# A change to a kernel

A Trainium2 kernel in raw Bass. Each change is traced through the code before it is run; then its result is given, and at the end why.

## The inputs

From the reference program:

~~~python
D_MODEL = 1024
BATCH = 1
SEQ = 512
DEPTH = 1
N_MEM = 256
CONV_CH = D_MODEL
CONV_WIDTH = 31
N_HEADS = 8
HEAD_DIM = D_MODEL // N_HEADS
ATTN_W = N_HEADS * HEAD_DIM
IDX_HEADS = 8
IDX_DIM = 64
TOPK_MAX = 256
Q_BLOCK = 128
X_HEADS = 4
X_HEAD_DIM = 128
X_W = X_HEADS * X_HEAD_DIM
D_FF = 4 * D_MODEL
EPS = 1e-6
IN_SIZES = (CONV_CH, CONV_CH, ATTN_W, ATTN_W, ATTN_W, IDX_HEADS * IDX_DIM, IDX_DIM, IDX_HEADS, D_MODEL, D_MODEL)
IN_WIDTH = sum(IN_SIZES)
ML_HEADS = 4
ML_QK = 64
ML_V = 128
ML_CONV = 4
ML_CHUNK = 64
MLA_HEADS = 8
MLA_NOPE = 64
MLA_ROPE = 32
MLA_V = 64
MLA_Q_RANK = 256
MLA_KV_RANK = 128
ROPE_THETA = 10000.0
D_FF_2 = 4 * D_MODEL
ML_WIDTH = ML_HEADS * ML_V
MLA_WIDTH = MLA_HEADS * MLA_V
MIX_WIDTH = ML_WIDTH + MLA_WIDTH
QK_COLS = 2 * ML_HEADS * ML_QK
GATE_COLS = 2 * ML_HEADS
IN_WIDTH_2 = QK_COLS + 2 * ML_WIDTH + GATE_COLS + MLA_Q_RANK + MLA_KV_RANK + MLA_ROPE
_drawn_inputs = setup_inputs
def setup_inputs(seed=0):
    out = dict(first_inputs(seed))
    for name, value in second_inputs(seed + 1).items():
        if name != "x":
            out[name + "_2"] = value
    return out
def setup_inputs(seed=0):
    import zlib
    import numpy as np
    out = dict(_drawn_inputs(seed))
    spreads = {}
    factors = {'norm_mix_g': 3.359,
     'b_gate': 8.0,
     'conv_ln_g': 5.128,
     'conv_ln_b': 5.342,
     'norm_x_g': 8.0,
     'norm_mem_g': 8.0,
     'conv_b_2': 15.195,
     'q_norm_2': 7.379,
     'kv_norm_2': 2.695,
     'norm_ffn_g': 4.187,
     'ml_head_norm_2': 7.511}
    for name, (base, spread) in spreads.items():
        noise = np.random.default_rng([zlib.crc32(name.encode()), seed]).standard_normal(out[name].shape)
        drawn = base * np.exp(spread * noise) if base else spread * noise
        out[name] = jnp.asarray(drawn.astype(out[name].dtype))
    for name, factor in factors.items():
        out[name] = (out[name] * factor).astype(out[name].dtype)
    return out
~~~

## The kernel

This version passes the check below. Parts that the changes do not touch are left out, as marked.

~~~python
from contextlib import ExitStack
import numpy as np
import concourse.bass as bass
from concourse import mybir
ALU = mybir.AluOpType
ACT = mybir.ActivationFunctionType
AX = mybir.AxisListType
F32 = mybir.dt.float32
F32R = mybir.dt.float32r
I32 = mybir.dt.int32
P = 128
D = 1024
# ... lines 13 to 25 left out
ML_HEADS = 4
# ... lines 27 to 67 left out
RING = 4
# ... lines 69 to 82 left out
STAGES = [("V", 8), ("KI", 1), ("QI", 4), ("MK", 4), ("MV", 4), ("C", 16), ("G", 13), ("ATT", 16),
          ("GL", 3), ("AO", 8), ("CO", 8), ("MX", 8), ("QX", 4), ("OX", 4), ("FF1", 40), ("CQ", 2), ("CKV", 1),
          ("KR", 1), ("QK", 4), ("UQ", 2), ("UKV", 1), ("OA", 1), ("VM", 4), ("OM", 3), ("WO", 8), ("FF2", 32)]
CH = {}
_n = 0
for _name, _count in STAGES:
    CH[_name] = _n
    _n += _count
CHUNKS = _n
OUTS = [("V", 8), ("KI", 1), ("QI", 4), ("MK", 4), ("MV", 2), ("C", 16), ("G", 13), ("ATT", 16),
        ("GL", 3), ("AO", 8), ("CO", 8), ("MX", 8), ("QX", 4), ("OX", 8), ("FF1", 40), ("CQ", 2), ("CKV", 1),
        ("KR", 1), ("QK", 4), ("UQ", 8), ("UKV", 8), ("OA", 1), ("VM", 4), ("OM", 3), ("WO", 11), ("FF2", 32)]
# ... lines 95 to 128 left out
    CON[_name] = _n
    _n += _count
NCONST = _n
EPS_COL, INV_COL, SIGN_COL, ONE_COL = 0, 1, 2, 3
TWO_PI = float(2 * np.pi)
PI_SAFE = float(np.nextafter(np.float32(np.pi), np.float32(0)))
PI_HI = 6.28125
PI_MID = float(np.float32(np.floor((TWO_PI - PI_HI) * 2.0 ** 21) / 2.0 ** 21))
PI_LO = float(np.float32(TWO_PI - PI_HI - PI_MID))
ROUND = 12582912.0
SEMAPHORES = """
angles centred cn_hi_done cn_ready cn_scaled conv_done convact_ready cq_squared f_sq floors_done
gains_ready gate_step gated gates_done gates_late gates_turned gcols_done hg_hi hg_ready ki_split kr_moved
kv_keys_done kv_odd kv_values_done late_landed ln_added ln_hi ln_inv ln_root ln_scaled ln_silu ln_squared ln_sum
logits_ready mem_added mem_scaled mem_squared mix_added mix_hi mix_ready ml_conv ml_decay ml_den ml_diag
ml_floor ml_gated ml_hi ml_inv ml_mrow ml_ones ml_out ml_ready ml_root ml_s ml_sT ml_saved ml_scaled ml_sq
ml_turned ml_var o_gated o_hi o_ready ox_first pT_copied pT_ready p_inv p_ready p_scaled
pad_zeroed post_added post_first post_scaled post_summed pv_done q_moved q_roped q_zeroed qi_split
# ... lines 147 to 153 stand in the diff
BESIDE = [3, 3, 2, 4, 4, 4, 4, 3, 3, 2, 0, 2, 2, 2, 1, 1, 2, 1, 2, 1, 1, 1, 2, 1, 2, 1, 1, 1]
BESIDE_DONE = {2: 0, 4: 1, 6: 2, 9: 3, 15: 4, 21: 5, 27: 6}
BESIDE_BANK = 7
CONV_AT = {0: 0, 4: 1}
SILU_AT = {4: (0, 2), 14: (1, 3)}
TWICE_AT = {5: 0, 16: 1}
Q_ZERO_AT = {3: 0, 12: 1}
KEYS_AT = {0: (1,), 4: (2, 3), 8: (4, 5), 10: (6, 7)}
GATES_AT = 1
ROOT_SEED = float(0x5F3759DF)
ROOT_STEPS = 3
LATE_CASTS = 17
def turned_at(h):
    return 10 + (h < ML_HEADS - 1)
EARLY_GATES = 13
CONV_LATE = 2
CONV_EARLY = KB - CONV_LATE
# ... lines 171 to 176 left out
def program(nc, stream, xT, memT, cols_in, consts_in, pos_in, out):
    with ExitStack() as ctx:
# ... lines 179 to 225 left out
        mcol = at("mcol", [P, 4, TB], small0 + 2720)
# ... lines 227 to 289 left out
        posi = at("posi", [P, T], G0 + 4096, I32)
# ... lines 291 to 346 left out
        sems = {n: sem(n) for n in SEMAPHORES.split()}
# ... lines 348 to 389 left out
        def _(sp):
            sp.dma_start(w_raw[:, 0, 0:T], stream[0][:, 0:T]).then_inc(sems["first_w"], 16)
            sp.dma_start(x_raw[:, 0, :], xT[:, 0, :]).then_inc(sems["first_x"], 16)
# ... lines 393 to 404 left out
            def left(s, g, which):
                q = HALVES[0] * s + g
                for name, last in zip(LEFT, (M1, M5, M4, M2)):
                    if name not in which:
                        continue
                    if g > 0:
                        sp.wait_ge(sems["dn_done"], done_before(s, g - 1) + 2 * (last + 1))
# ... lines 412 to 424 left out
            def rows_back(head, turned):
                rows = p_parts[head].rearrange("(g i) (h n) -> h i g n", g=RING, h=RING)
                for h in range(RING):
                    sp.dma_start(turned[PART * h:PART * h + PART, :, :, :].rearrange("i g k j -> i g (k j)"), rows[h]
                                 ).then_inc(sems["p_landed"], 16)
            def parts_out(G):
                sp.wait_ge(sems["pT_ready"], 4 * G + 4)
                sp.dma_start(p_parts[G], d_parts[parts_at(G)][:, :, :, :].rearrange("p g k j -> p (g k j)")
                             ).then_inc(sems["p_stored"], 16)
            def parts_back(G):
                sp.wait_ge(sems["p_stored"], 16 * (G + 1))
# ... lines 436 to 467 left out
            for c in range(CH["FF1"] + UPS[0] + 4, CH["OA"] + 5):
                ring(c)
            def latent_out(h, done, k):
                sp.wait_ge(sems["pT_ready"], 4 * (MLA_G + h) + done)
                sp.wait_ge(sems["p_stored"], 16 * (HEADS + 2 * h + done - 3))
                sp.dma_start(p_parts[HEADS + h].rearrange("p (g k j) -> p g k j", g=RING, k=TRIANGLE)[:, :, k, :],
                             l_parts[:, :, k, :]).then_inc(sems["p_stored"], 16)
            def latent_back(h):
                sp.wait_ge(sems["p_stored"], 16 * (HEADS + 2 * h + 2))
# ... lines 477 to 481 left out
            rings_at = {6: CH["OA"] + 5, 7: CH["OA"] + 6, 10: CH["OA"] + 7, 12: CH["WO"], 15: CH["WO"] + 1,
# ... lines 483 to 499 left out
            def residual_out(j):
                sp.wait_ge(sems["pT_ready"], TURNED_BEFORE + j + 1)
                if j > 0:
                    sp.wait_ge(sems["p_stored"], 16 * (STORED_BEFORE + j))
                sp.dma_start(r_parts[j], r_turned[:, j % 2, :]).then_inc(sems["p_stored"], 16)
            def residual_back(tb):
                sp.wait_ge(sems["p_stored"], 16 * (STORED_BEFORE + KB))
                for g in range(RING):
                    block = slice((RING * tb + g) * PART, (RING * tb + g + 1) * PART)
                    sp.dma_start(res_tok[PART * g:PART * g + PART, tb, :].rearrange("i (b n) -> i b n", n=PART),
                                 r_parts.rearrange("j (a i) t -> i (j a) t", i=PART)[:, :, block]
                                 ).then_inc(sems["p_landed"], 16)
# ... lines 512 to 521 left out
            sp.wait_ge(sems["dn_done"], done_before(1, HALVES[1] - 1) + 2 * (M7 + 1))
            sp.dma_start(gain_row[:, :], stream[CHUNKS + 4 * (sum(HALVES) + 1)]).then_inc(sems["late_landed"], 16)
            for tb in range(TB):
                for h in range(2):
                    sp.wait_ge(sems["y_written"], 2 * tb + h + 1)
# ... lines 527 to 529 left out
        def _(pool):
            nc.gpsimd.memset(warm[:, :], 0.0).then_inc(sems["pad_zeroed"], 1)
            nc.gpsimd.memset(conv_in[:, :, 0:PAD], 0.0).then_inc(sems["pad_zeroed"], 1)
            def remainder(c, j):
                pool.wait_ge(w_hi_done, c + 1)
                nc.gpsimd.tensor_tensor(w_lo[:, j, :], w_raw[:, j, :], w_hi[:, j, :].bitcast(F32),
                                        ALU.subtract).then_inc(w_lo_done, 1)
            def late_rest(s, g):
                q = HALVES[0] * s + g
                pool.wait_ge(sems["b_ready"], b_at(s, 4 * g + 2, 5))
                pool.wait_ge(sems["dn_sum"], 4 * q + 4)
                if g > 0:
                    pool.wait_ge(sems["apart_lo"], APART + PRODUCTS * q + SLOT["S2"] + 1)
                for name in ("L22", "L12", "S4") if g > 0 else ("S2", "L22", "L12", "S4"):
                    n = SLOT[name]
                    pool.wait_ge(sems["apart_hi"], APART + PRODUCTS * q + n + 1)
                    nc.gpsimd.tensor_tensor(dn_rest[:, n, :], dn_raw[:, n, :], dn_top[n].bitcast(F32), ALU.subtract
                                            ).then_inc(sems["apart_lo"], 1)
# ... lines 548 to 554 left out
            pool.wait_ge(sems["apart_hi"], 1)
            first_remainder(0, sems["apart_lo"])
# ... lines 557 to 559 left out
            with pool.Fori(1, CH["FF1"] // RING) as i:
                for j in range(RING):
                    remainder(RING * i + j, j)
            for c in range(CH["FF1"] // RING * RING, CH["FF1"] + 3):
                remainder(c, c % RING)
            for g in range(HALVES[0]):
                late_rest(0, g)
                if g == 0:
                    pool.wait_ge(w_lo_done, CH["FF1"] + 4)
                for c in range(CH["FF1"] + 4 * (g + 1), CH["FF1"] + 4 * (g + 2)):
                    remainder(c, c % RING)
            for c in range(CH["FF1"] + UPS[0] + 4, CH["CQ"] // RING * RING):
                remainder(c, c % RING)
            pool.wait_ge(sems["pv_done"], 4 * MLA_G)
            pool.wait_ge(w_lo_done, CH["CQ"] // RING * RING)
            nc.gpsimd.memset(qh[spare, :, :], 0.0).then_inc(sems["qk_rows_zeroed"], 1)
            pool.wait_ge(sems["qk_rows_zeroed"], 1)
            for c in range(CH["CQ"] // RING * RING, CH["OA"]):
                remainder(c, c % RING)
            pool.wait_ge(sems["cn_ready"], 3)
# ... lines 580 to 585 stand in the diff
                pool.wait_ge(sems["rstd_ready"], 8)
                pool.wait_ge(sems["s_ready"], 4 * MLA_G + unit + 1)
                for i in steps:
                    j = i % KB
                    if i < KB:
                        gain = col("norm_final_g", j).to_broadcast([P, T])
                        nc.gpsimd.tensor_tensor(res[:, j, :], res[:, j, :], gain, ALU.mult).then_inc(sems["x2_gained"], 1)
                    else:
                        pool.wait_ge(sems["x2_gained"], j + 1)
                        nc.gpsimd.tensor_tensor(res[:, j, :], res[:, j, :], rstd[:, :], ALU.mult
                                                ).then_inc(sems["x2_done"], 1)
            def ml_lo(h):
                pool.wait_ge(sems["ml_hi"], h + 1)
                if h == 1:
                    pool.wait_ge(sems["rope_done"], MLA_HEADS)
                nc.gpsimd.tensor_tensor(mix_lo[h], hml[:, h % 2, :], mix_hi[h].bitcast(F32), ALU.subtract
                                        ).then_inc(sems["ml_ready"], 1)
            residual_steps = {15: (0, 1), 16: (2, 3), 17: (4, 5), 18: (6, 7), 23: (8, 9), 24: (10, 11), 25: (12, 13),
                              26: (14, 15)}
# ... lines 605 to 610 stand in the diff
                second_residual(unit, residual_steps[unit])
# ... lines 612 to 617 stand in the diff
            remainder(CH["WO"], 0)
# ... lines 619 to 624 stand in the diff
            ml_lo(2)
            pool.wait_ge(sems["ml_var"], ML_HEADS)
            remainder(CH["WO"] + 3, 3)
            ml_lo(3)
            with pool.Fori(mix + 1, last) as i:
                for j in range(RING):
                    remainder(RING * i + j, j)
            def post_add(h, j):
                t = slice(h * HT, h * HT + HT)
                pool.wait_ge(sems["post_scaled"], KB * h + j + 1)
                pool.wait_ge(sems["x2_done"], KB)
                nc.gpsimd.tensor_tensor(res[:, j, t], res[:, j, t], mixed[:, j, t], ALU.add
                                        ).then_inc(sems["post_added"], 1)
            remainder(CH["FF2"], 0)
            for j in range(1, KB):
                post_add(0, j)
            pool.wait_ge(w_lo_done, CH["FF2"] + 3)
            remainder(CH["FF2"] + 3, 3)
# ... lines 643 to 646 left out
            remainder(CH["FF2"] + 6, 2)
            remainder(CH["FF2"] + 7, 3)
            late_rest(1, 1)
            for g in range(2, HALVES[1]):
                for c in range(CH["FF2"] + 4 * g, CH["FF2"] + 4 * g + 4):
                    remainder(c, c % RING)
                late_rest(1, g)
            for c in range(CH["FF2"] + UPS[1], CHUNKS):
                remainder(c, c % RING)
            for i, name in enumerate(LEFT):
                n = SLOT[name]
                pool.wait_ge(sems["apart_hi"], APART + PRODUCTS * sum(HALVES) + i + 1)
                nc.gpsimd.tensor_tensor(dn_rest[:, n, :], dn_raw[:, n, :], dn_top[n].bitcast(F32), ALU.subtract
                                        ).then_inc(sems["apart_lo"], 1)
        @block.tensor
        def _(pe):
# ... lines 663 to 719 left out
            def stat(n, bank, parts, width=T):
                for k, (s, v, part) in enumerate(parts):
                    if s is not None:
                        pe.wait_ge(s, v)
                    m = mm(ps[bank][:, 0:width], ones, part, k == 0, k == len(parts) - 1)
                m.then_inc(sems["stat_ready"], 1)
            def token_scales(squares, src, n, part=None, last=None):
                if part in (None, 0):
# ... lines 728 to 736 left out
                if part in (None, 1):
# ... lines 738 to 781 left out
            def x_scales(part, when):
                def beside(t, b):
                    if (t, b) == when:
                        if part == 0:
                            pe.wait_ge(consts_landed, 16)
                        token_scales((sems["squares_added"], KB - 1), x_sq[:, 0, :], 1, part)
                return beside
            def first_values():
                for kk in range(2):
                    w = slice(kk * T, (kk + 1) * T)
                    pe.wait_ge(w_hi_done if kk else sems["apart_hi"], 1)
# ... lines 793 to 795 left out
                    pe.wait_ge(w_lo_done if kk else sems["apart_lo"], 1)
# ... lines 797 to 806 left out
            token_major(CH["V"], O["V"], TB, xu_hi, xu_lo, sems["start_ready"], 0, x_scales(0, (3, 2)), first=1)
            token_major(CH["V"] + 4, O["V"] + 4, TB, xu_hi, xu_lo, beside=x_scales(1, (0, 0)))
            stage("KI", 1, a_hi, a_lo, T, sems["start_ready"], KB)
            for j in range(4):
                if j == 3:
# ... lines 812 to 815 left out
                    m.then_inc(sems["wi_turned"], 1)
# ... lines 817 to 828 left out
            def mem_keys(j, part):
                c, o = CH["MK"] + j, O["MK"] + j
                ks = (range(0, 3), range(3, 6), range(6, 8))[part]
# ... lines 832 to 890 left out
            def dsa_values(G):
                pe.wait_ge(sems["p_landed"], 16 * RING * (G + 1))
# ... lines 893 to 970 left out
            def ff_up(s, j, ks=range(KB), ready=None, base=0):
                c, o = ff_chunk_at(s, j), ff_out_at(s, j)
                g = j // 4
                if g > 0 and ks[0] == 0 and up_bank(s, j) < RING:
                    pe.wait_ge(sems["dn_evac"], evac_before(s, min(g, HALVES[s]) - 1) + 2 * (M4 + 1))
                chunk(c, c % RING, o if up_bank(s, j) < RING else None, up_bank(s, j), a_hi, a_lo, T, ready, base, ks=ks)
            def product(s, g, n, x, banks):
                q = HALVES[0] * s + g
                pe.wait_ge(sems["apart_lo"], APART + PRODUCTS * q + n + 1)
                for h in range(2):
# ... lines 981 to 988 left out
                    m.then_inc(sems["dn_done"], 1)
            def ff_down(s, g, norm=None):
                last, evac = 4 * g + 2, evac_before(s, g)
                if g > 0:
                    pe.wait_ge(sems["dn_evac"], evac_before(s, g - 1) + 2 * (M2 + 1))
                pe.wait_ge(sems["b_ready"], b_at(s, last, 1))
                product(s, g, M1, E1, (4, 5))
                if g > 0:
                    pe.wait_ge(sems["dn_evac"], evac)
# ... lines 998 to 1002 left out
                pe.wait_ge(sems["b_ready"], b_at(s, last, 2))
                product(s, g, M5, T1, (6, 7))
                pe.wait_ge(sems["b_ready"], b_at(s, last, 3))
                product(s, g, M7, T3, (0, 1))
                pe.wait_ge(sems["b_ready"], b_at(s, last, 4))
# ... lines 1008 to 1010 left out
                pe.wait_ge(sems["dn_evac"], evac + 2 * (M7 + 1))
                product(s, g, M4, T4, (0, 1))
                pe.wait_ge(sems["dn_evac"], evac + 2 * (M1 + 1))
                pe.wait_ge(sems["b_ready"], b_at(s, last, 5))
                product(s, g, M2, O1, (4, 5))
                pe.wait_ge(sems["dn_evac"], evac + 2 * (M5 + 1))
                product(s, g, M3, O2, (6, 7))
            def turn_block(i):
                if i == 0:
                    pe.wait_ge(sems["dn_evac"], evac_before(0, HALVES[0]) + WHOLE_STEPS)
                if i >= RING:
                    pe.wait_ge(sems["dn_evac"], added_at(i - RING))
# ... lines 1023 to 1025 left out
                m.then_inc(sems["dn_done"], 1)
            def ff_last():
# ... lines 1028 to 1032 left out
                for j in range(UPS[0] + KB, UPS[0] + 2 * KB):
                    c, o = ff_chunk_at(0, j), ff_out_at(0, j)
                    chunk(c, c % RING, o, o % RING, b_hi, b_lo, T, sems["b_ready"] if j == UPS[0] + KB else None,
# ... lines 1036 to 1067 left out
            for t in range(2):
                c = CH["UQ"] + t
                pe.wait_ge(w_lo_done, c + 1)
                for j in range(4):
# ... lines 1072 to 1079 left out
                    if j < 3:
                        m.then_inc(sems["uq_out"], 1)
# ... lines 1082 to 1107 left out
            def values_step(tb, k):
# ... lines 1109 to 1121 left out
                elif k == KB - 1:
                    m.then_inc(sems["vm_rows"], 1)
            def gate_step(j, k):
                c, o = CH["OM"] + j, O["OM"] + j
# ... lines 1126 to 1135 left out
            def ml_score(h, st):
                if 3 <= st < 3 + TB:
                    jb = st - 3
# ... lines 1139 to 1146 left out
            def ml_value(h, st):
                if 4 <= st < 4 + TB:
                    jb = st - 4
# ... lines 1150 to 1156 left out
                    part = sT[:, u % 2, 0:T - jb * P]
                    for qb in range(jb, TB):
                        m = mm(ml_block(qb, ML_V + 1), part[:, (qb - jb) * P:(qb - jb + 1) * P], v_ml[:, jb, h, :],
# ... lines 1160 to 1192 left out
            def latent_values(h):
                pe.wait_ge(sems["p_landed"], 16 * RING * (HEADS + h + 1))
# ... lines 1195 to 1201 left out
            c, o = CH["OA"], O["OA"]
            chunk(c, c % RING, o, o % RING, a_hi, a_lo, ks=range(4))
            pe.wait_ge(evac_dve, O["OA"] - DVE_FROM)
# ... lines 1205 to 1256 left out
            def wo_part(n, ks=range(KB)):
# ... lines 1258 to 1266 left out
                if ks[-1] == KB - 1:
                    m.then_inc(chunk_done if a > 0 else sems["half_done"], 1)
            def wo_sums(h):
                last = WO_HALF * (h + 1) - 1
                pe.wait_ge(sems["part_ssq"], (WO_HALF - 1) * (h + 1))
                pe.wait_ge(sems["part_sq"], last + 1)
# ... lines 1273 to 1276 left out
                m.then_inc(sems["half_sums"], 1)
# ... lines 1278 to 1321 left out
            def norm_pre_mlp():
                pe.wait_ge(sems["post_tree"], 6)
# ... lines 1324 to 1337 left out
            def end_down(n, ks=range(LAST)):
# ... lines 1339 to 1345 left out
                elif n < 2 * RING:
                    pe.wait_ge(sems["dn_evac"], evac_before(1, HALVES[1]))
                else:
                    pe.wait_ge(sems["z_done"], 2 * (n - 2 * RING) + 1)
                o = ps[n % (2 * RING)][:, 0:b - a]
                for k in ks:
                    m = SLOT[LEFT[k]]
                    if n == 0:
                        pe.wait_ge(sems["apart_lo"], APART + PRODUCTS * sum(HALVES) + k + 1)
                        pe.wait_ge(sems["b_ready"], b_before(1, HALVES[1]) + k + 1)
# ... lines 1356 to 1359 left out
                if ks[-1] == LAST - 1:
                    last.then_inc(sems["dn_done"], 1)
# ... lines 1362 to 1370 left out
        def _(act):
# ... lines 1372 to 1430 left out
            act.wait_ge(sems["first_w"], 16)
            A.copy(w_hi[:, 0, 0:T], w_raw[:, 0, 0:T]).then_inc(sems["apart_hi"], 1)
            act.wait_ge(cols_landed, 16)
            for i in range(RING):
                if i == 0:
                    act.wait_ge(sems["first_x"], 16)
# ... lines 1437 to 1624 left out
            def top(s, g, *names):
                q = HALVES[0] * s + g
                for name in names:
# ... lines 1628 to 1630 left out
                    else:
                        act.wait_ge(sems["dn_sum"], 4 * q + {"S3": 1, "S1": 2, "S2": 3, "S4": 4}[name])
                    if g > 0:
                        act.wait_ge(sems["dn_done"], done_before(s, g - 1) + 2 * (n + 1))
                    else:
                        act.wait_ge(chunk_done, CH[NAME[s]])
                    A.copy(dn_top[n], dn_raw[:, n, :]).then_inc(sems["apart_hi"], 1)
            def square_up(s, j):
# ... lines 1639 to 1645 left out
                if j >= 4:
                    act.wait_ge(sems["b_ready"], b_at(s, j - 4, 5))
                A.activation(ff_f[:, j % 4, :], ff_t[:, j % 2, :], ACT.Square).then_inc(sems["f_sq"], 1)
            def even_casts(s, j):
                f, p = 32 * s + j, j // 2 % 2
                act.wait_ge(sems["f_sq"], f + 1)
                if j >= 4:
                    act.wait_ge(sems["dn_done"], done_before(s, j // 4))
                A.copy(f7_hi[:, p, E1, :], ff_f[:, j % 4, 0:HT]).then_inc(sems["b_cast"], 1)
                act.wait_ge(sems["b_sum"], sum_at(s, j, 1))
                A.copy(f7_hi[:, p, T1, :], t1_of(p)).then_inc(sems["b_cast"], 1)
            def odd_casts(s, j):
                f, p = 32 * s + j, j // 2 % 2
                act.wait_ge(sems["b_sum"], sum_at(s, j, 2))
                A.copy(f7_hi[:, p, T3, :], comb[:, 1, :]).then_inc(sems["b_cast"], 1)
                act.wait_ge(sems["b_sum"], sum_at(s, j, 4))
                A.copy(f7_hi[:, p, T2:T4 + 1, :], comb[:, 2:4, :]).then_inc(sems["b_cast"], 1)
                act.wait_ge(sems["f_sq"], f + 1)
                A.copy(f7_hi[:, p, O1:O2 + 1, :], ff_f[:, j % 4, :].rearrange("p (h t) -> p h t", h=2)
                       ).then_inc(sems["b_cast"], 1)
# ... lines 1666 to 1678 left out
            def ff_last(last, beside):
                s = 0
                for j in range(UPS[0], UPS[0] + 2 * KB):
# ... lines 1682 to 1684 left out
                    if i < KB:
                        f = 32 * s + j
                        act.wait_ge(evac_dve, o + 1 - DVE_FROM)
                        if i >= 2:
                            act.wait_ge(sems["b_ready"], b_before(s, HALVES[0]) + i - 1)
                        A.activation(ff_f[:, i % 2, :], ff_t[:, i % 2, :], ACT.Square).then_inc(sems["f_sq"], 1)
                        act.wait_ge(sems["f_sq"], f + 1)
                        A.copy(b_hi[:, i, :], ff_f[:, i % 2, :]).then_inc(sems["b_cast"], 1)
# ... lines 1693 to 1695 left out
            def rotary(j):
                if j == 0:
                    act.wait_ge(sems["dn_done"], done_before(0, HALVES[0]))
# ... lines 1699 to 1759 left out
            def open_gate(j):
                act.wait_ge(evac_dve, (O["OA"] if j == 0 else O["OM"] + j - 1) + 1 - DVE_FROM)
# ... lines 1762 to 1766 left out
            for t in range(2):
                c, o = CH["UQ"] + t, O["UQ"] + 4 * t
                round_to(c)
                act.wait_ge(sems["uq_out"], 3 * t + 3)
# ... lines 1771 to 1782 left out
            def ml_step(h, st):
                if st == -1:
# ... lines 1785 to 1790 left out
                if 2 <= st < 2 + TB:
                    jb = st - 2
# ... lines 1793 to 1802 left out
                if st == 7:
                    act.wait_ge(sems["ml_out"], 4 * (h + 1))
                    if h >= 1:
                        act.wait_ge(sems["ml_inv"], h)
                    for qb in range(TB):
                        m = A.activation(ml_square[:, qb * P:(qb + 1) * P], ml_block(qb, ML_V), ACT.Square,
                                         accum_out=mcol[:, 2, qb:qb + 1])
                    m.then_inc(sems["ml_sq"], 1)
                if st == 8 and h == ML_HEADS - 1:
                    act.wait_ge(sems["ml_var"], h + 1)
                    A.activation(mcol[:, 3, :], mcol[:, 2, :], ACT.Sqrt).then_inc(sems["ml_root"], 1)
                if st == turned_at(h) + 1:
                    act.wait_ge(sems["ml_gated"], h + 1)
                    A.copy(mix_hi[h], hml[:, h % 2, :]).then_inc(sems["ml_hi"], 1)
            cast_at = {8: CH["VM"] + 1, 12: CH["VM"] + 2, 15: CH["VM"] + 3, 17: CH["OM"], 19: CH["OM"] + 1,
                       24: CH["OM"] + 2, 30: CH["WO"]}
            def ml_hook(n):
# ... lines 1820 to 1831 left out
                for i, j in enumerate(SILU_AT.get(n, ())):
                    act.wait_ge(sems["ml_conv"], 2 * ML_TAPS * (1 + (n > 4)))
                    if j >= 2:
                        if j == 3:
                            act.wait_ge(sems["qk_silu"], 3)
                        A.activation(k_tanh[:, :], qk_ml[:, j, :], ACT.Tanh, scale=0.5).then_inc(sems["qk_tanh"], 1)
                        continue
                    act.wait_ge(sems["q_zeroed"], 2 * (j + 1))
                    for e in range(2):
                        r = slice(ML_QK * e, ML_QK * e + ML_QK)
                        A.activation(q_ml[2 * j + e][r, :], qk_ml[r, j, :], ACT.Tanh, scale=0.5
                                     ).then_inc(sems["qk_tanh"], 1)
# ... lines 1844 to 1865 left out
            round_to(CH["OA"])
# ... lines 1867 to 1883 left out
            def wo_square(n):
# ... lines 1885 to 1888 left out
                elif n % WO_HALF == WO_HALF - 1:
                    act.wait_ge(sems["part_ssq"], (n // WO_HALF) * (WO_HALF - 1) + 1)
                A.activation(sq[:, (WO_WHOLE + n) % 2, a:b], mixed[:, j, a:b], ACT.Square).then_inc(sems["part_sq"], 1)
            def half_root(h, n, bank):
                c = slice(2 * h, 2 * h + 2)
                act.wait_ge(sems["half_sums"], n)
                A.activation(ncol[:, c], ps[bank][:, c], ACT.Sqrt, bias=eps, scale=1.0 / D
                             ).then_inc(sems["half_rooted"], 1)
# ... lines 1897 to 1906 left out
            def post_square(h, j):
                t = slice(h * HT, h * HT + HT)
                A.activation(mixed[:, j, t], res[:, j, t], ACT.Square).then_inc(sems["post_sq"], 1)
# ... lines 1910 to 1967 left out
            def end_cast(i):
                square_up(1, UPS[1] + i)
                if i == 0:
                    act.wait_ge(sems["dn_done"], done_before(1, HALVES[1]))
                act.wait_ge(sems["f_sq"], 32 + UPS[1] + i + 1)
                A.copy(end_hi[:, i, :], ff_f[:, i, :]).then_inc(sems["b_cast"], 1)
            def end_square(n):
                tb, a, b = ENDS[n]
                act.wait_ge(sems["z_done"], z_added(n))
                if n >= 2:
                    act.wait_ge(sems["z_root"], z_at(n - 2) + 1)
                if n == 0:
                    act.wait_ge(sems["rstd_ready"], 13)
                A.activation(z_sq[:, n % 2, 0:b - a], ytok[:, tb, a:b], ACT.Square, accum_out=z_sum[:, n:n + 1]
                             ).then_inc(sems["z_root"], 1)
                act.wait_ge(sems["z_root"], z_at(n) + 1)
                A.activation(z_part[:, n:n + 1], z_sum[:, n:n + 1], ACT.Sqrt if n in LAST_END else ACT.Identity,
                             scale=r4_col[:, tb:tb + 1], bias=eps if a == 0 else z_part[:, n - 1:n]
                             ).then_inc(sems["z_root"], 1)
# ... lines 1987 to 1996 left out
        def _(dve):
# ... lines 1998 to 2116 left out
            dve.wait_ge(sems["wi_turned"], 1)
            V.tensor_copy(wiT[:, :, :], ps[5][:, 0:TB * IDX_HEADS].rearrange("p (t h) -> p t h", t=TB)
                          ).then_inc(sems["wi_copied"], 1)
            split_queries(3)
            dve.wait_ge(sems["wi_copied"], 1)
# ... lines 2122 to 2135 left out
            for _ in range(TOPK // 8):
                for b in range(1, TB):
                    if steps >= 3:
                        dve.wait_ge(sems["topk_step"], steps - 2)
                    V.max(top8[:, b - 1, :], score[:, b, 0:(b + 1) * P]).then_inc(sems["topk_step"], 1)
                    steps += 1
                for b in range(1, TB):
                    dve.wait_ge(sems["topk_step"], steps - 2)
                    s = score[:, b, 0:(b + 1) * P]
                    V.match_replace(s, top8[:, b - 1, :], s, TAKEN).then_inc(sems["topk_step"], 1)
                    steps += 1
            dve.wait_ge(sems["topk_step"], steps)
# ... lines 2148 to 2248 left out
            def dsa_turn(n):
                G, qb = n // 4, n % 4
                dve.wait_ge(sems["p_scaled"], n + 1)
                if G > 1 and qb == 0:
                    dve.wait_ge(sems["p_stored"], 16 * (G - 1 if G < HEADS - 1 else G))
# ... lines 2254 to 2356 left out
            def left_sum(s, g, name):
# ... lines 2358 to 2363 left out
                if name == "S3":
                    landed("L11")
                    landed("L21")
                    if g > 0:
                        dve.wait_ge(sems["dn_done"], base + 2 * (M7 + 1))
                    ins = V.tensor_tensor(slot("S3"), slot("L11"), slot("L21"), ALU.subtract)
                elif name == "S1":
                    landed("L22")
                    dve.wait_ge(sems["dn_sum"], 4 * q + 1)
                    ins = V.tensor_tensor(slot("S1"), slot("L21"), slot("L22"), ALU.add)
                elif name == "S2":
                    if g > 0:
                        dve.wait_ge(sems["dn_done"], base + 2 * (M6 + 1))
                    dve.wait_ge(sems["dn_sum"], 4 * q + 2)
                    ins = V.tensor_tensor(slot("S2"), slot("S1"), slot("L11"), ALU.subtract)
                else:
                    landed("L12")
                    if g > 0:
                        dve.wait_ge(sems["dn_done"], base + 2 * (M3 + 1))
                    dve.wait_ge(sems["dn_sum"], 4 * q + 3)
                    ins = V.tensor_tensor(slot("S4"), slot("L12"), slot("S2"), ALU.subtract)
                ins.then_inc(sems["dn_sum"], 1)
            def early_rest(s, g, name):
                q, n = HALVES[0] * s + g, SLOT[name]
                dve.wait_ge(sems["apart_hi"], APART + PRODUCTS * q + n + 1)
                dve.wait_ge(sems["apart_lo"], APART + PRODUCTS * q + n)
                dve.wait_ge(sems["dn_sum"], 4 * q + 3)
                V.tensor_tensor(dn_rest[:, n, :], dn_raw[:, n, :], dn_top[n].bitcast(F32), ALU.subtract
                                ).then_inc(sems["apart_lo"], 1)
# ... lines 2393 to 2401 left out
            def even_block(s, j):
# ... lines 2403 to 2405 left out
                if j >= 4:
                    dve.wait_ge(sems["b_ready"], b_at(s, j - 4, 5))
                V.tensor_tensor(t1_of(p), block_f[:, HT:T], block_f[:, 0:HT], ALU.subtract
                                ).then_inc(sems["b_sum"], 1)
            def even_lo(s, j):
                p = j // 2 % 2
                dve.wait_ge(sems["b_cast"], b_at(s, j, 1))
                V.tensor_tensor(f7_lo[:, p, E1, :], ff_f[:, j % 4, 0:HT], f7_hi[:, p, E1, :].bitcast(F32), ALU.subtract
                                ).then_inc(sems["b_ready"], 1)
                dve.wait_ge(sems["b_cast"], b_at(s, j, 2))
                V.tensor_tensor(f7_lo[:, p, T1, :], t1_of(p), f7_hi[:, p, T1, :].bitcast(F32), ALU.subtract
                                ).then_inc(sems["b_ready"], 1)
            def odd_block(s, j):
# ... lines 2419 to 2421 left out
                if j >= 3:
                    dve.wait_ge(sems["b_ready"], b_at(s, j - 2, 5))
                V.tensor_tensor(comb[:, 1, :], odd_f[:, HT:T], even_f[:, HT:T], ALU.subtract).then_inc(sems["b_sum"], 1)
                V.tensor_tensor(comb[:, 2, :], odd_f[:, HT:T], t1_of(p), ALU.subtract).then_inc(sems["b_sum"], 1)
                dve.wait_ge(sems["b_sum"], sum_at(s, j, 3))
                V.tensor_tensor(comb[:, 3, :], odd_f[:, 0:HT], comb[:, 2, :], ALU.subtract).then_inc(sems["b_sum"], 1)
                dve.wait_ge(sems["b_cast"], b_at(s, j, 3))
                V.tensor_tensor(f7_lo[:, p, T3, :], comb[:, 1, :], f7_hi[:, p, T3, :].bitcast(F32), ALU.subtract
                                ).then_inc(sems["b_ready"], 1)
                dve.wait_ge(sems["b_cast"], b_at(s, j, 4))
                V.tensor_tensor(f7_lo[:, p, T2:T4 + 1, :], comb[:, 2:4, :], f7_hi[:, p, T2:T4 + 1, :].bitcast(F32),
                                ALU.subtract).then_inc(sems["b_ready"], 1)
                dve.wait_ge(sems["b_cast"], b_at(s, j, 5))
                V.tensor_tensor(f7_lo[:, p, O1:O2 + 1, :], odd_f.rearrange("p (h t) -> p h t", h=2),
                                f7_hi[:, p, O1:O2 + 1, :].bitcast(F32), ALU.subtract).then_inc(sems["b_ready"], 1)
            def take(s, g, n, dst, banks):
                for h in range(2):
                    dve.wait_ge(sems["dn_done"], done_before(s, g) + 2 * n + h + 1)
                    bank = ps[banks[h]][:, :]
                    if g == 0:
                        V.tensor_copy(dst[h], bank).then_inc(sems["dn_evac"], 1)
                    else:
                        dve.wait_ge(sems["dn_evac"], evac_before(s, g - 1) + 2 * n + h + 1)
                        V.tensor_tensor(dst[h], bank, dst[h], ALU.add).then_inc(sems["dn_evac"], 1)
# ... lines 2446 to 2451 left out
            def residual_turn(j):
                if j == 0:
                    dve.wait_ge(sems["post_added"], 2 * (KB - 1))
                if j >= 2:
                    dve.wait_ge(sems["p_stored"], 16 * (STORED_BEFORE + j - 1))
# ... lines 2457 to 2489 left out
            def ff_whole(s):
                last = evac_before(s, HALVES[s])
                top, end = slice(0, 2), slice(2, 4)
                def whole(n, dst, src):
                    dve.wait_ge(sems["dn_evac"], last + n)
                    V.tensor_tensor(dst, dst, src, ALU.add).then_inc(sems["dn_evac"], 1)
# ... lines 2496 to 2502 left out
                if s == 0:
                    V.tensor_tensor(r2[:, :], rstd[:, :], rstd[:, :], ALU.mult).then_inc(sems["dn_evac"], 1)
            def add_turned(i):
                bank = ps[4 + i % RING][:, :]
                dve.wait_ge(sems["dn_done"], done_before(0, HALVES[0]) + i + 1)
                if i == 0:
                    dve.wait_ge(sems["dn_evac"], evac_before(0, HALVES[0]) + WHOLE_STEPS + 1)
                else:
                    dve.wait_ge(sems["dn_evac"], added_at(i - 1))
                V.tensor_tensor(y_part[:, :], bank, r2[:, :], ALU.mult).then_inc(sems["dn_evac"], 1)
                dve.wait_ge(sems["dn_evac"], added_at(i) - 1)
                V.tensor_tensor(res[:, i, :], res[:, i, :], y_part[:, :], ALU.add).then_inc(sems["dn_evac"], 1)
            def ff_last(last, beside):
                for j in range(UPS[0], UPS[0] + 2 * KB):
# ... lines 2517 to 2520 left out
                    if i < KB:
# ... lines 2522 to 2526 left out
                        dve.wait_ge(sems["b_cast"], b_before(0, HALVES[0]) + i + 1)
                        V.tensor_tensor(b_lo[:, i, :], ff_f[:, i % 2, :], b_hi[:, i, :].bitcast(F32), ALU.subtract
                                        ).then_inc(sems["b_ready"], 1)
                        if i >= 3 and i < 7:
                            add_turned(2 * i - 5)
                    else:
                        if i == KB:
                            dve.wait_ge(sems["dn_evac"], added_at(KB - 1))
# ... lines 2535 to 2552 left out
            def stepwise(ins, n):
                ins.then_inc(sems["rope_step"], 1)
                dve.wait_ge(sems["rope_step"], n)
            def rotary(j):
# ... lines 2557 to 2560 left out
                if KB < j < KB + 3:
# ... lines 2562 to 2566 left out
                    for i, part in enumerate((PI_HI, PI_MID, PI_LO)):
                        stepwise(V.scalar_tensor_tensor(out=dst, in0=kq, scalar=-part, in1=src, op0=ALU.mult,
# ... lines 2569 to 2650 left out
            def chained(ins):
                ins.then_inc(sems["row_step"], 1)
                steps[0] += 1
                dve.wait_ge(sems["row_step"], steps[0])
            chained(V.memset(gt[g4, 5, :], 0.0))
            chained(V.memset(gt[:, 4, :], 0.0))
            dve.wait_ge(sems["kr_moved"], 1)
            dve.wait_ge(sems["rope_step"], 15)
            chained(V.tensor_tensor(rot[rr, 0, :], krT[rr, :], cosT[rr, :], ALU.mult))
            chained(V.tensor_tensor(rot[rr, 1, :], rot[rr, 1, :], sinT[rr, :], ALU.mult))
            chained(V.tensor_tensor(krT[rr, :], rot[rr, 0, :], rot[rr, 1, :], ALU.add))
            qk_out(2)
            dve.wait_ge(sems["gate_step"], 5)
            chained(V.tensor_scalar(gt[g4, 1, :], gt[g4, 1, :], col("b_gates_2", 1, p1=ML_HEADS), 0.0,
                                    ALU.add, ALU.min))
            chained(V.tensor_tensor(gt[g4, 1, :], gt[g4, 1, :], gt[g4, 2, :], ALU.subtract))
            qk_out(3)
            for t in range(2):
                o = O["UQ"] + 4 * t
                for i, table in enumerate((cosT, sinT)):
                    dve.wait_ge(sems["uq_out"], 3 * t + i + 1)
# ... lines 2672 to 2676 left out
                if t == 1:
                    V.tensor_copy(kh[rr, 0, :], krT[rr, :]).then_inc(sems["rope_done"], 1)
                    chained(V.tensor_tensor_scan(gt[g4, 3, :], gt[g4, 1, :], gt[g4, 5, :], 0.0, ALU.add, ALU.add))
# ... lines 2680 to 2693 left out
            def beside_out(i):
                bank = ps[BESIDE_BANK][:, :]
                if i < TB:
                    if i < TB - 1:
                        dve.wait_ge(sems["vm_rows"], i + 1)
# ... lines 2699 to 2703 left out
                else:
                    dve.wait_ge(chunk_done, CH["OM"] + i - TB + 1)
                    gate_out(i - TB + 1, bank)
            def ml_score_step(h, st):
                if 3 <= st < 3 + TB:
                    jb = st - 3
# ... lines 2710 to 2713 left out
                        dve.wait_ge(sems["ml_out"], u - 1)
                    w = slice(0, T - jb * P)
                    V.scalar_tensor_tensor(out=sT[:, u % 2, w], in0=ps[3][:, w], scalar=0.25 * float(ML_QK) ** -0.5,
                                           in1=decay[:, u % 2, w], op0=ALU.mult, op1=ALU.mult
                                           ).then_inc(sems["ml_sT"], 1)
                if st == 8:
                    dve.wait_ge(sems["ml_sq"], h + 1)
                    dve.wait_ge(sems["floors_done"], 1)
                    for i, sign in enumerate((-1.0, 1.0)):
                        for b in range(2):
                            c = slice(2 * b, 2 * b + 2)
                            V.scalar_tensor_tensor(out=mcol[:, 0, c], in0=ml_norms(b), scalar=sign,
                                                   in1=mcol[:, 0, c] if i else fcols[:, c, h],
                                                   op0=ALU.mult, op1=ALU.max).then_inc(sems["ml_floor"], 1)
                        dve.wait_ge(sems["ml_floor"], 4 * h + 2 * i + 2)
                    V.scalar_tensor_tensor(out=mcol[:, 1, :], in0=mcol[:, 0, :], scalar=EPS, in1=mcol[:, 0, :],
                                           op0=ALU.mult, op1=ALU.mult).then_inc(sems["ml_den"], 1)
# ... lines 2731 to 2748 stand in the diff
                    if h >= 1:
                        dve.wait_ge(sems["ml_decay"], TB * h)
                    for b in range(TB):
# ... lines 2752 to 2759 stand in the diff
                        V.reciprocal(mcol[:, 3, :], mcol[:, 3, :]).then_inc(sems["ml_inv"], 1)
                    dve.wait_ge(sems["ml_inv"], h + 1)
                    for qb in range(TB):
                        m = V.tensor_scalar(ml_rows[:, qb, :], ml_block(qb, ML_V), mcol[:, 3, qb:qb + 1], None, ALU.mult)
                    m.then_inc(sems["ml_scaled"], 1)
            def gate_head(n, heads):
                for h in heads:
                    if n - ML_START - ML_EVERY * h == turned_at(h):
                        dve.wait_ge(sems["ml_turned"], h + 1)
                        dve.wait_ge(sems["o_gated"], 2 * h + 2)
                        if h >= 2:
                            dve.wait_ge(sems["ml_ready"], h - 1)
                        V.tensor_tensor(hml[:, h % 2, :], ps[0][:, :], ogate[:, h, :], ALU.mult
                                        ).then_inc(sems["ml_gated"], 1)
            def twice_silu(pair, out, x, t, n):
                dve.wait_ge(sems["qk_tanh"], 3 * pair + n + 1)
                V.scalar_tensor_tensor(out=out, in0=t, scalar=1.0, in1=x, op0=ALU.add, op1=ALU.mult
# ... lines 2777 to 2821 left out
            def latent_turn(n):
                qb = n % 4
                dve.wait_ge(sems["p_scaled"], U0 + n + 1)
                if n >= 4 and qb in (0, 3):
                    dve.wait_ge(sems["p_stored"], 16 * (HEADS + 2 * (n // 4) - (qb == 0)))
# ... lines 2827 to 2837 left out
            chained(V.tensor_tensor(gt[g4, 0, :], gt[g4, 0, :], gt[g4, 3, :], ALU.subtract))
            chained(V.tensor_tensor_scan(gt[g4, 4, :], gt[g4, 5, :], gt[g4, 0, :], 0.0, ALU.add, ALU.max))
            dve.wait_ge(chunk_done, CH["OA"] + 1)
            gate_out(0, ps_of(O["OA"]))
# ... lines 2842 to 2866 left out
            def wo_out(n):
                j, a, b = WO_PARTS[n]
                if a == 0:
                    dve.wait_ge(sems["half_done"], n + 1)
# ... lines 2871 to 2873 left out
            def wo_add(n):
                _, a, b = WO_PARTS[n]
                dve.wait_ge(sems["part_sq"], n + 1)
                if n % WO_HALF:
                    dve.wait_ge(sems["part_ssq"], (n // WO_HALF) * (WO_HALF - 1) + n % WO_HALF)
                else:
                    dve.wait_ge(sems["ssq_added"], 3 * KB + WO_WHOLE)
                V.tensor_tensor(ssq[:, a:b], ssq[:, a:b], sq[:, (WO_WHOLE + n) % 2, a:b], ALU.add
                                ).then_inc(sems["part_ssq"], 1)
            def half_spread(h, n):
                c = ncol[:, 2 * h:2 * h + 2]
                dve.wait_ge(sems["half_rooted"], n)
# ... lines 2886 to 2890 left out
            def post_scale(h, j):
# ... lines 2892 to 2896 left out
                if j == 0:
                    dve.wait_ge(sems["x2_done"], KB)
# ... lines 2899 to 2906 left out
            def post_tree(h):
                t = slice(h * HT, h * HT + HT)
                dve.wait_ge(sems["post_sq"], KB * (h + 1))
                for n, half in enumerate((4, 2, 1)):
                    V.tensor_tensor(mixed[:, 0:half, t], mixed[:, 0:half, t], mixed[:, half:2 * half, t], ALU.add
                                    ).then_inc(sems["post_tree"], 1)
                    dve.wait_ge(sems["post_tree"], 3 * h + n + 1)
# ... lines 2914 to 2971 left out
            post_tree(0)
            post_tree(1)
# ... lines 2974 to 3004 left out
            for i in range(LAST):
                dve.wait_ge(sems["b_cast"], b_before(1, HALVES[1]) + i + 1)
                V.tensor_tensor(end_lo[:, i, :], ff_f[:, i, :], end_hi[:, i, :].bitcast(F32), ALU.subtract
                                ).then_inc(sems["b_ready"], 1)
            def end_add(n):
                tb, a, b = ENDS[n]
                dve.wait_ge(sems["dn_done"], done_before(1, HALVES[1]) + n + 1)
                if n == 0:
                    dve.wait_ge(sems["dn_evac"], evac_before(1, HALVES[1]) + WHOLE_STEPS)
                    dve.wait_ge(sems["late_landed"], 48)
                V.tensor_tensor(ytok[:, tb, a:b], ps[n % (2 * RING)][:, 0:b - a], ytok[:, tb, a:b], ALU.add
                                ).then_inc(sems["z_done"], 1)
            def end_gain(n):
                tb, a, b = ENDS[n]
                dve.wait_ge(sems["z_done"], z_added(n))
                if tb >= 2:
                    dve.wait_ge(sems["y_written"], 2 * tb - 2)
                V.scalar_tensor_tensor(out=z_gain[tb % 2][:, a:b], in0=ytok[:, tb, a:b], scalar=r2_col[:, tb:tb + 1],
                                       in1=gain_row[:, a:b], op0=ALU.mult, op1=ALU.mult).then_inc(sems["z_done"], 1)
            def end_out(tb):
                n = LAST_END[tb]
                scale = z_part[:, n:n + 1]
                dve.wait_ge(sems["z_root"], z_at(n) + 2)
                V.reciprocal(scale, scale).then_inc(sems["rstd_ready"], 1)
                dve.wait_ge(sems["rstd_ready"], 14 + tb)
                if tb == 0:
                    dve.wait_ge(sems["p_landed"], 16 * (LANDED_BEFORE + RING * TB))
                dve.wait_ge(sems["z_done"], z_gained(n))
                for h in range(2):
                    d = slice(h * T, h * T + T)
                    V.scalar_tensor_tensor(out=res_tok[:, tb, d], in0=z_gain[tb % 2][:, d], scalar=scale,
                                           in1=res_tok[:, tb, d], op0=ALU.mult, op1=ALU.add
                                           ).then_inc(sems["y_written"], 1)
# ... lines 3038 to 3187 left out
~~~

## The check

Each version is built for the chip and then run in the instruction-level simulator with its race detector on. The run must end, and the outputs must be finite and agree with the reference within bounds. A version can fail by a data race, a semaphore race, a deadlock, NaN or inf, wrong values, a read of memory that it has not written, or a refusal by the build. The simulator fills memory that was never written with NaN and refuses most reads of bytes that still belong to an earlier tile. The race detector takes semaphore waits and drains, with what follows from them, as order. Queue order serves between TensorE's matmuls and transposes, except in the row-tile case below; on another engine it does not order a compute instruction's write after an earlier compute instruction's read, whatever the distance. It also counts as data races, when nothing orders them, two engines on one PSUM bank and 32-partition quadrant, reads included; two matmuls from different row tiles of one tiling mode into one bank and quadrant; and two Pool instructions in which different Q7 cores both read or both write the same 16 partitions, the cores being counted from each operand's start partition. A wait on an engine's compute instruction covers its earlier compute instructions. Most reads of SBUF or PSUM bytes last written under another tensor's name are refused, padding included.

## Change 1, to the kernel above

~~~diff
--- before.py
+++ after.py
@@ -147,7 +147,7 @@
 qk_rows_zeroed qk_silu relu_ready res_sq res_sqg rope_done rope_q rope_step row_step rows_done rstd_ready
 rt_step rt_turned s_masked s_ready scales_ready score_added sines spread_done squares
 squares_added ssq_added ssqg_added start_hi start_ready start_scaled stat_ready stat_root tap_done
-topk_step uq_out vm_rows wi_copied wi_turned x2_done x2_gained apart_hi apart_lo dn_sum dn_done dn_evac b_sum b_cast b_ready z_done z_root y_written half_done half_rooted half_sums part_sq part_ssq qk_tanh post_tree post_sq first_w first_x p_stored p_landed
+topk_step uq_out vm_rows wi_copied wi_turned x2_done x2_gained apart_hi apart_lo dn_sum dn_done dn_evac b_sum b_cast b_ready z_done z_root y_written half_done half_rooted half_sums part_sq part_ssq qk_tanh post_tree post_sq first_w first_x p_stored p_landed root_step
 """
 ML_EVERY, ML_START = 7, 3
 ML_END = ML_EVERY * (ML_HEADS - 1) + ML_START + 13
@@ -580,6 +580,24 @@
             pool.wait_ge(w_lo_done, CH["OA"])
             nc.gpsimd.memset(kh[spare, :, :], 0.0).then_inc(sems["qk_rows_zeroed"], 1)
             pool.wait_ge(sems["qk_rows_zeroed"], 2)
+            root_steps = [0]
+            def stepped(ins):
+                ins.then_inc(sems["root_step"], 1)
+                root_steps[0] += 1
+                pool.wait_ge(sems["root_step"], root_steps[0])
+            def inverse_root(h):
+                part, x, y = mcol[:, 0, :], mcol[:, 2, :], mcol[:, 3, :]
+                pool.wait_ge(sems["ml_var"], h + 1)
+                stepped(nc.gpsimd.tensor_scalar(y.bitcast(I32), x.bitcast(I32), -0.5, ROOT_SEED, ALU.mult, ALU.add))
+                for i in range(ROOT_STEPS):
+                    stepped(nc.gpsimd.tensor_tensor(part, y, y, ALU.mult))
+                    stepped(nc.gpsimd.tensor_tensor(part, part, x, ALU.mult))
+                    stepped(nc.gpsimd.tensor_scalar(part, part, -0.5, 1.5, ALU.mult, ALU.add))
+                    m = nc.gpsimd.tensor_tensor(y, y, part, ALU.mult)
+                    if i < ROOT_STEPS - 1:
+                        stepped(m)
+                    else:
+                        m.then_inc(sems["ml_inv"], 1)
             for c in range(CH["OA"], CH["OM"]):
                 remainder(c, c % RING)
             def second_residual(unit, steps):
@@ -605,6 +623,7 @@
             def behind_diagonals(heads):
                 pool.wait_ge(sems["ml_diag"], TB * heads)
             remainder(CH["OM"], CH["OM"] % RING)
+            inverse_root(0)
             behind_diagonals(2)
             remainder(CH["OM"] + 1, (CH["OM"] + 1) % RING)
             for unit in (15, 16):
@@ -612,6 +631,7 @@
             pool.wait_ge(sems["qk_silu"], 6)
             for unit in (17, 18):
                 second_residual(unit, residual_steps[unit])
+            inverse_root(1)
             behind_diagonals(3)
             remainder(CH["OM"] + 2, (CH["OM"] + 2) % RING)
             ml_lo(0)
@@ -619,6 +639,7 @@
             remainder(CH["WO"] + 1, 1)
             for unit in (23, 24, 25, 26):
                 second_residual(unit, residual_steps[unit])
+            inverse_root(2)
             behind_diagonals(4)
             ml_lo(1)
             remainder(CH["WO"] + 2, 2)
@@ -2731,18 +2752,6 @@
                     dve.wait_ge(sems["ml_den"], h + 1)
                     V.scalar_tensor_tensor(out=mcol[:, 2, :], in0=mcol[:, 2, :], scalar=1.0 / ML_V,
                                            in1=mcol[:, 1, :], op0=ALU.mult, op1=ALU.add).then_inc(sems["ml_var"], 1)
-            def inverse_root(h):
-                part, x, y = mcol[:, 0, :], mcol[:, 2, :], mcol[:, 3, :]
-                dve.wait_ge(sems["ml_var"], h + 1)
-                chained(V.tensor_scalar(y.bitcast(I32), x.bitcast(I32), -0.5, ROOT_SEED, ALU.mult, ALU.add))
-                for i in range(ROOT_STEPS):
-                    chained(V.scalar_tensor_tensor(out=part, in0=y, scalar=-0.5, in1=y, op0=ALU.mult, op1=ALU.mult))
-                    chained(V.tensor_tensor(part, part, x, ALU.mult))
-                    m = V.scalar_tensor_tensor(out=y, in0=part, scalar=1.5, in1=y, op0=ALU.add, op1=ALU.mult)
-                    if i < ROOT_STEPS - 1:
-                        chained(m)
-                    else:
-                        m.then_inc(sems["ml_inv"], 1)
             def ml_step(h, st):
                 if st == 1:
                     dve.wait_ge(sems["ml_mrow"], 16 * (h + 1))
@@ -2752,8 +2761,6 @@
                         V.scalar_tensor_tensor(out=negm_diag[:, b, :], in0=mrow[:, b * P:(b + 1) * P], scalar=-1.0,
                                                in1=con("maskT", P), op0=ALU.mult, op1=ALU.add
                                                ).then_inc(sems["ml_diag"], 1)
-                if st == 8 and h < ML_HEADS - 1:
-                    inverse_root(h)
                 if st == 9:
                     if h == ML_HEADS - 1:
                         dve.wait_ge(sems["ml_root"], 1)
~~~

### Trace

1. Hunks in order.
 - The semaphore list gains `root_step`.
 - Pool gains `stepped` and `inverse_root(h)`: reads of `mcol[:, 2, :]`, writes of `mcol[:, 0, :]` and `mcol[:, 3, :]`, a wait on `ml_var`, increments of `root_step` and `ml_inv`.
 - Pool calls `inverse_root(0)` after `remainder(CH["OM"], ...)`.
 - Pool calls `inverse_root(1)` after the residual units 17 and 18.
 - Pool calls `inverse_root(2)` after the residual units 23 to 26.
 - DVE loses the `inverse_root` definition.
 - DVE loses its call at `st == 8 and h < ML_HEADS - 1`.

2. `root_step`: only Pool increments it, 12 times a head less the last multiplication. Count: 1 seed + 3 rounds of 4 = 13 instructions, of which 12 go through `stepped` and the 13th increments `ml_inv`. `root_steps[0]` runs 1..12, 13..24, 25..36, each value awaited straight after its increment. Every link of the chain has its wait. The name is declared, so `sems` holds it.

3. Operands. `mcol` is allocated by `at("mcol", [P, 4, TB], small0 + 2720)` beside other SBUF buffers such as `posi`; it is not a `ps` bank, and ACT writes it by `accum_out`. Pool may use SBUF. The Pool forms are `tensor_scalar` with two immediates and two-input `tensor_tensor`, both already within Pool's elementwise set. The seed takes the integer bits through fp32 arithmetic, as on DVE; an all-integer 32-bit TENSOR_TENSOR add is natively integer on Pool, but the seed is a `tensor_scalar`. Algebra: the old form was y·(1.5 − 0.5·y²x); the new one forms y², times x, times −0.5 plus 1.5, times y. It is the same Newton step up to rounding.

4. Data hazards on `mcol`. Is x ready on Pool? `ml_var` at h+1 is incremented by DVE's write of `mcol[:, 2, :]`, and Pool waits for it. That DVE write itself follows `ml_den`, the last printed read of `mcol[:, 0, :]`, so Pool's overwrite of `part` is ordered. Does ACT overwrite row 2 too early? At `st == 7` it waits `ml_inv` at h, which follows Pool's last read. Does Pool overwrite row 3 for head 1 while DVE still scales head 0? `ml_var` = 2 is a later DVE instruction than head 0's `tensor_scalar` scalings, and a wait on an engine's compute instruction covers its earlier compute ones. These close.

5. `ml_inv` with two incrementing engines: Pool gives 1, 2, 3, and DVE's `V.reciprocal` for head 3 gives 4. DVE has passed `wait_ge(sems["ml_inv"], h + 1)` for h = 2, value 3, before head 3's `st == 9`. The increments are ordered.

6. Progress. Formerly DVE produced `ml_inv` itself at `st == 8`; now it waits at `st == 9` for a Pool instruction sitting at a fixed place in Pool's queue. What must Pool pass first? For head 0 the call follows `remainder(CH["OM"], CH["OM"] % RING)`, whose first line is `pool.wait_ge(w_hi_done, c + 1)`. Summing STAGES: OA = 152, VM = 153..156, OM = 157..159, WO = 160. So Pool needs `w_hi_done` at 158, the rounding of chunk 157.

7. Who rounds chunk 157, and when? ACT's table reads `cast_at = {8: CH["VM"] + 1, 12: CH["VM"] + 2, 15: CH["VM"] + 3, 17: CH["OM"], ...}`: at hook 17. The body of `ml_hook` that uses the table is left out; the table's keys share the index n with `SILU_AT.get(n, ())`.

8. Which ACT waits come before hook 17? A head starts at ML_START + ML_EVERY·h = 3 + 7h, as `gate_head` spells out with `n - ML_START - ML_EVERY * h == turned_at(h)`. For head 0, `turned_at(0)` = 10 + 1 = 11. ACT's `if st == turned_at(h) + 1:` is st 12, so n = 15, and it runs `act.wait_ge(sems["ml_gated"], h + 1)`, value 1. Hook 15 precedes hook 17 on ACT's one queue.

9. Who gives `ml_gated` = 1? DVE's `gate_head` at n = 3 + 11 = 14. DVE reaches head 0's `st == 9` at n = 12, where `dve.wait_ge(sems["ml_inv"], h + 1)` with h = 0 holds it. In addition `gate_head` waits `ml_turned` for the turned `ml_rows`, which DVE writes after that wait.

10. The circle for head 0: DVE at n = 12 waits `ml_inv` ≥ 1; Pool's `inverse_root(0)` stands behind `remainder(157)`; that waits `w_hi_done` ≥ 158; ACT casts 157 at hook 17; ACT stands at n = 15 waiting `ml_gated` ≥ 1; DVE gives that at n = 14, behind n = 12. Could a different order inside a hook break it? No: 15 and 17 are two hooks apart, and a cast placed before or after the steps of its own hook changes nothing. Before the change DVE needed nothing from Pool here.

11. Head 1: `st == 9` at n = 3 + 7 + 9 = 19. Before `inverse_root(1)`, Pool passes chunk 158, cast at hook 19, and units up to 18. ACT's wait for `ml_gated` = 2 is at n = 3 + 7 + 12 = 22, after 19. The casts alone make no circle there.

12. Head 2: `st == 9` at n = 3 + 14 + 9 = 26. Pool first passes `remainder(CH["WO"], 0)`, chunk 160, cast at hook 30, while ACT waits `ml_gated` = 3 at n = 3 + 14 + 12 = 29. DVE gives that at n = 28, behind its wait at 26. A second circle of the same kind, were the first absent.

13. Forecast: data order, arithmetic and semaphore ownership hold in steps 2 to 5. The circle of step 10 depends on no timing and is met first; the one of step 12 would follow. What remains unseen is the body of `ml_hook`, which could only escape if ACT's hook index ran differently from DVE's. The kernel is expected to stop with DVE, Pool and ACT waiting on each other.

Verdict before the run: it deadlocks (chance of passing: 7 in 100).

### Result

The version passed the check.

## Why change 1 passed

A near version deadlocked:

~~~text
DeadlockException: Deadlock detected!
simulate(): machine quiescent with 53 timeline(s) still parked — deadlock:
  core 0 I-10340: parked on SemWait { wait: SyncWait { sync_type: semaphore, id: 183, ant_name: Some("p_inv"), wait_mode: sem_ge_imm, wait_value: Some(52), wait_reg: None }, receive_overhead_ns: 8 }
  core 0 I-1087: parked on SemWait { wait: SyncWait { sync_type: semaphore, id: 176, ant_name: Some("ml_var"), wait_mode: sem_ge_imm, wait_value: Some(1), wait_reg: None }, receive_overhead_ns: 35 }
[cut]
~~~

From that version to this one:

~~~diff
--- before.py
+++ after.py
@@ -599,8 +599,6 @@
                     else:
                         m.then_inc(sems["ml_inv"], 1)
-            for c in range(CH["OA"], CH["OM"] - 1):
+            for c in range(CH["OA"], CH["OM"]):
                 remainder(c, c % RING)
-            inverse_root(0)
-            remainder(CH["OM"] - 1, (CH["OM"] - 1) % RING)
             def second_residual(unit, steps):
                 pool.wait_ge(sems["rstd_ready"], 8)
@@ -626,4 +624,5 @@
                 pool.wait_ge(sems["ml_diag"], TB * heads)
             remainder(CH["OM"], CH["OM"] % RING)
+            inverse_root(0)
             behind_diagonals(2)
             remainder(CH["OM"] + 1, (CH["OM"] + 1) % RING)
~~~

The easiest place to break is Pool's queue position: head 0's `inverse_root(0)` waits for `ml_var` 1, so nothing that leads to `ml_var` 1 may stand behind it.

All four VM chunks do lead there. `ml_value` for head 0 uses `v_ml[:, jb, h, :]` at hooks 7 to 10, and `BESIDE_DONE` completes value rows 0 to 3 at hooks 2, 4, 6 and 9. The near version put `inverse_root(0)` before `remainder(CH["OM"] - 1, ...)`, chunk 156, the last VM chunk. Its message shows a wait on `ml_var` 1. In that version only Pool can wait for that value, since ACT's wait is for head 3 alone. I-10340's engine is not printed; its `p_inv` 52 stall is likely downstream.

The line that holds is `for c in range(CH["OA"], CH["OM"]):` ahead of the call. Chunk 157 also precedes the call. The first 32 `BESIDE` steps end at hook 9 and hook 10 has 0, so chunk 157's product starts at hook 11. Its cast cannot need head 0's root unless the old kernel already stalled: the gated head waits for `ml_turned`, and the turn on TensorE likely follows the start of that product.

The ordering rule comes from the code, and the message agrees. Data order on `mcol` rests on `ml_var` and `ml_inv`.

On a chip. No chip run of this version is shown, and a pass in the simulator leaves that open.

The trace in hindsight. Step 7 went wrong. It read `17: CH["OM"]` as hook 17 because "the table's keys share the index n with `SILU_AT.get(n, ())`", though it also noted that the lookup is not printed.

The starting kernel, which passes, refutes the reading that chunk 157 is first cast at hook 17. The same table has `15: CH["VM"] + 3`, while `BESIDE_DONE` needs the value rows by hooks 2 to 9, and ACT at `st == 7` (hook 10) waits `ml_out` 4. A first cast of chunk 156 at hook 15 would hang that kernel. `OM` at 17 likewise clashes with `15: 4`, the completion of chunk 157's product.

Steps 8 to 10 place the waits of head 0 correctly, but the circle in step 10 lacks its cast link. Step 10's "two hooks apart" is therefore unsupported. Step 11's cast positions, and step 12's second circle through key 30, fall with the same assumption; the passing version has neither circle. Step 13's claim that `ml_hook` "could only escape if ACT's hook index ran differently from DVE's" is false as well: an unprinted cast of chunk 157 at an earlier hook escapes too. Steps 2 to 5 stand.

To carry over. When a computation moves to another engine's queue behind other waits, list what its input needs from that queue, and test any assumed schedule index against the kernel known to pass before building a circle on it.
